# A change to a kernel

A Trainium2 kernel in Tile. Each change is traced through the code before it is run; then its result is given, and at the end why.

## The inputs

From the reference program:

~~~python
D_MODEL = 1024
BATCH = 1
SEQ = 2048
DEPTH = 1
CTX_LEN = 256
GRID_W = 64
ROPE_THETA = 10000.0
Q_BLOCK = 128
LN_EPS = 1e-5
RMS_EPS = 1e-6
SUBLN_EPS = 1e-5
MLA_HEADS = 8
MLA_NOPE = 64
MLA_ROPE = 32
MLA_V = 64
MLA_Q_LORA = 384
MLA_KV_LORA = 256
MLA_WIDTH = MLA_HEADS * MLA_V
MLA_SCALE = (MLA_NOPE + MLA_ROPE) ** -0.5
DIFF_HEADS = 4
DIFF_HD = 64
DIFF_WIDTH = DIFF_HEADS * 2 * DIFF_HD
DIFF_SCALE = DIFF_HD ** -0.5
IN_SPLITS = (
    MLA_Q_LORA,
    MLA_KV_LORA,
    MLA_ROPE,
    MLA_WIDTH,
    DIFF_WIDTH,
    DIFF_WIDTH,
    DIFF_WIDTH,
    DIFF_WIDTH,
    2 * D_MODEL,
)
N_IN = sum(IN_SPLITS)
IN_OFFSETS = tuple(int(o) for o in np.cumsum(IN_SPLITS)[:-1])
ALPHA = (2 * DEPTH) ** 0.25
BETA = (8 * DEPTH) ** -0.25
kernel_name = "hybrid_mla_diffattn_dit_layer"
_drawn_inputs = setup_inputs
def setup_inputs(seed: int = 0) -> dict:
    key = jax.random.key(seed)
    ks = jax.random.split(key, 20)
    nrm = lambda k, shape, s: jax.random.normal(k, shape, jnp.float32) * s
    L, D = DEPTH, D_MODEL
    return {
        "x": nrm(ks[0], (BATCH, SEQ, D), 1.0),
        "c": nrm(ks[1], (BATCH, D), 1.0),
        "ctx": nrm(ks[2], (BATCH, CTX_LEN, D), 1.0),
        "c_ctx": nrm(ks[3], (D,), 1.0),
        "w_mod": nrm(ks[4], (L, D, 3 * D), 0.5 * D ** -0.5),
        "b_mod": nrm(ks[5], (L, 3 * D), 0.01),
        "w_in": nrm(ks[6], (L, D, N_IN), D ** -0.5),
        "mla_q_norm": 1.0 + nrm(ks[7], (L, MLA_Q_LORA), 0.01),
        "mla_kv_norm": 1.0 + nrm(ks[8], (L, MLA_KV_LORA), 0.01),
        "w_uq": nrm(ks[9], (L, MLA_Q_LORA, MLA_HEADS * (MLA_NOPE + MLA_ROPE)), MLA_Q_LORA ** -0.5),
        "w_ukv": nrm(ks[10], (L, MLA_KV_LORA, MLA_HEADS * (MLA_NOPE + MLA_V)), MLA_KV_LORA ** -0.5),
        "diff_lambda": nrm(ks[11], (L, 4, DIFF_HD), 0.1),
        "diff_subln": 1.0 + nrm(ks[12], (L, 2 * DIFF_HD), 0.01),
        "w_oa": nrm(ks[13], (L, MLA_WIDTH, D), BETA * MLA_WIDTH ** -0.5),
        "w_ob": nrm(ks[14], (L, DIFF_WIDTH, D), BETA * DIFF_WIDTH ** -0.5),
        "w_out": nrm(ks[15], (L, D, D), BETA * D ** -0.5),
        "ln_g": 1.0 + nrm(ks[16], (L, D), 0.01),
        "ln_b": nrm(ks[17], (L, D), 0.01),
    }
def setup_inputs(seed=0):
    import zlib
    import numpy as np
    out = dict(_drawn_inputs(seed))
    spreads = {}
    factors = {'ctx': 8.0,
     'c_ctx': 8.0,
     'b_mod': 8.0,
     'mla_q_norm': 8.0,
     'mla_kv_norm': 8.0,
     'w_uq': 8.0,
     'w_ukv': 6.794,
     'diff_lambda': 8.0,
     'diff_subln': 64.0,
     'w_oa': 6.748,
     'ln_g': 31.871,
     'ln_b': 32.84,
     'w_ob': 3.148}
    for name, (base, spread) in spreads.items():
        noise = np.random.default_rng([zlib.crc32(name.encode()), seed]).standard_normal(out[name].shape)
        drawn = base * np.exp(spread * noise) if base else spread * noise
        out[name] = __import__('jax').numpy.asarray(drawn.astype(out[name].dtype))
    for name, factor in factors.items():
        out[name] = (out[name] * factor).astype(out[name].dtype)
    return out
~~~

## The kernel

This version passes the check below. Parts that the changes do not touch are left out, as marked.

~~~python
import math
from contextlib import ExitStack
import concourse.bass as bass
import concourse.tile as tile
from concourse import mybir
from concourse.masks import make_identity
from concourse._compat import with_exitstack
F32 = mybir.dt.float32
F32R = mybir.dt.float32r
F16 = mybir.dt.float16
I32 = mybir.dt.int32
AF = mybir.ActivationFunctionType
ALU = mybir.AluOpType
PSUM = bass.MemoryType.PSUM
DRAM = bass.MemoryType.DRAM
P = 128
D = 1024
NL = 2048
NC = 256
NT = NL + NC
KT = D // P
NKT = NT // P
H = 8
G = 4
LN_EPS = 1e-5
RMS_EPS = 1e-6
SUB_EPS = 1e-5
MLA_SCALE = 96.0 ** -0.5
DIFF_SCALE = 64.0 ** -0.5
LAM_INIT = 0.8 - 0.6 * math.exp(0.0)
ALPHA = 2.0 ** 0.25
PSC = 16384.0
# ... lines 33 to 39 stand in the diff
MASK16 = [i ^ 16 for i in range(32)]
@with_exitstack
def layer_kernel(ctx: ExitStack, tc: tile.TileContext, x, c, ctxt, c_ctx, w_mod, b_mod, w_in,
                 mla_q_norm, mla_kv_norm, w_uq, w_ukv, diff_lambda, diff_subln, w_oa, w_ob, w_out,
                 ln_g, ln_b, rope_m, rope_d, out):
    nc = tc.nc
    pe, dve, act, pool, sp = nc.tensor, nc.vector, nc.scalar, nc.gpsimd, nc.sync
    LQ = act
    x, ctxt = x[0], ctxt[0]
    w_mod, b_mod, w_in, w_uq, w_ukv = w_mod[0], b_mod[0], w_in[0], w_uq[0], w_ukv[0]
    w_oa, w_ob, w_out = w_oa[0], w_ob[0], w_out[0]
    out = out[0]
    cp = ctx.enter_context(tc.tile_pool(name="consts", bufs=1))
    dr = ctx.enter_context(tc.tile_pool(name="scratch", bufs=1, space=DRAM))
    def dram(name, shape, dt):
        return dr.tile(shape, dt, tag=name, name=name)
    hT_s = [dram(f"hT{b}", [P, 2, KT, 512], F32) for b in range(2)]
    cq_s = [dram(f"cq{t}", [P, NL], F32) for t in range(3)]
    ckv_s = [dram(f"ckv{t}", [P, NT], F32) for t in range(2)]
    qn_s = [dram(f"qn{t}", [P, 2, NL], F32) for t in range(4)]
    qr_s = [dram(f"qr{t}", [P, 2, NL], F32) for t in range(2)]
    kn_s = [dram(f"kn{t}", [P, 2, NT], F32) for t in range(4)]
    kr_s = dram("kr", [32, 2, NT], F32)
    v_s = [dram(f"v{t}", [P, NT], F32) for t in range(4)]
# ... lines 64 to 73 stand in the diff
    ones = cp.tile([P, P], F32, tag="ones", name="ones")
    pool.memset(ones, 1.0)
    def split(t32, hi, lo, eng_hi=act, eng_lo=dve):
        if eng_hi is act:
            act.copy(hi, t32)
        else:
            eng_hi.tensor_copy(hi, t32)
        eng_lo.tensor_tensor(lo, t32, hi.bitcast(F32) if hi.dtype == F32R else hi, op=ALU.subtract)
    def mm3(ps, w, m, first, last):
        (wh, wl), (mh, ml) = w, m
        pe.matmul(ps, wh, mh, start=first, stop=False)
# ... lines 85 to 94 stand in the diff
        dve.tensor_tensor(q, q, r, op=ALU.mult)
        return q
    def row_rsqrt(tp, ps_pool, tag, sqs, cnt, eps, n):
        m = n // P
        pss = ps_pool.tile([P, 512], F32, tag=tag, name="pss")
        for t in range(m):
            for k, s2 in enumerate(sqs):
                pe.matmul(pss[:, t:t + 1], s2[:, t * P:(t + 1) * P], ones[:, 0:1], start=(k == 0), stop=(k == len(sqs) - 1))
        ms = tp.tile([P, 4], F32, tag="ms", name="ms", bufs=1)
        dve.tensor_scalar(ms[:, :m], pss[:, :m], 1.0 / cnt, eps, op0=ALU.mult, op1=ALU.add)
        pr = ps_pool.tile([P, 512], F32, tag=tag, name="prow")
        for t0 in range(0, m, 2):
            r = rsqrt(tp, ms[:, t0:t0 + 2], 2)
            for t in range(2):
                pe.transpose(pr[:, (t0 + t) * P:(t0 + t + 1) * P], r[:, t:t + 1].broadcast_to((P, P)), ident)
        return pr[:, :n]
    def rdma(o, i):
        sp.dma_start(o.bitcast(F32) if o.dtype == F32R else o, i.bitcast(F32) if i.dtype == F32R else i)
    cols = cp.tile([P, 22], F32, tag="cols", name="cols")
    s1 = cp.tile([P, KT, 2], F32, tag="s1", name="s1")
    shf = cp.tile([P, KT, 2], F32, tag="shf", name="shf")
    sc = cp.tile([P, KT, 2], F32, tag="sc", name="sc")
    lamc = cp.tile([P, 4], F32, tag="lamc", name="lamc")
    subc = cp.tile([P, 1], F32, tag="subc", name="subc")
    vmax = cp.tile([P, 2, 36], F32, tag="vmax", name="vmax")
    pool.memset(vmax, 0.0)
    vsc = cp.tile([P, 4], F32, tag="vsc", name="vsc")
# ... lines 122 to 129 stand in the diff
        hf_p = st.enter_context(tc.tile_pool(name="pxf", bufs=2, side="right"))
        mst = ExitStack()
        sp0 = mst.enter_context(tc.tile_pool(name="pm0", bufs=1))
        mp = mst.enter_context(tc.tile_pool(name="pm1", bufs=8))
        cc = sp0.tile([P, 2, KT], F32, tag="cc", name="cc")
        sp.dma_start(cc[:, 0, :], c[0].rearrange("(p j) -> p j", j=KT))
        sp.dma_start(cc[:, 1, :], c_ctx.rearrange("(p j) -> p j", j=KT))
        th = sp0.tile([P, 2, KT], F32, tag="th", name="th")
        act.activation(th, cc, AF.Tanh, scale=0.5)
        dve.scalar_tensor_tensor(th, th, 1.0, cc, op0=ALU.add, op1=ALU.mult)
        dve.tensor_scalar(sc.rearrange("p j i -> p i j"), th, 0.5, None, op0=ALU.mult)
        rows = sp0.tile([22, P], F32, tag="rows", name="rows")
        act.dma_start(rows[0:16, :], b_mod[0:2048].rearrange("(r p) -> r p", p=P))
        act.dma_start(rows[16:19, :], mla_q_norm[0].rearrange("(r p) -> r p", p=P))
        act.dma_start(rows[19:21, :], mla_kv_norm[0].rearrange("(r p) -> r p", p=P))
        act.dma_start(rows[21:22, :], diff_subln)
        pr = ps_t.tile([P, 512], F32, tag="pt", name="pr")
        pe.transpose(pr[:, :22], rows, ident[:22, :22])
        act.copy(cols, pr[:, :22])
        dve.tensor_scalar(subc, cols[:, 21:22], 1.0 - LAM_INIT, None, op0=ALU.mult)
        lb = sp0.tile([P, 4, 64], F32, tag="lb", name="lb")
        act.dma_start(lb, diff_lambda[0].rearrange("a b -> (a b)").partition_broadcast(P))
# ... lines 152 to 154 left out
        dve.tensor_reduce(lsum, lpr, axis=mybir.AxisListType.X, op=ALU.add)
        lex = sp0.tile([P, 4], F32, tag="lex", name="lex")
        act.activation(lex[:, 0:2], lsum, AF.Exp)
        dve.tensor_tensor(lamc[:, 0:1], lex[:, 1:2], lex[:, 0:1], op=ALU.subtract)
        dve.tensor_scalar(lamc[:, 0:1], lamc[:, 0:1], -LAM_INIT, None, op0=ALU.add)
        dve.scalar_tensor_tensor(lamc[:, 1:2], lamc[:, 0:1], -1.0, lamc[:, 0:1], op0=ALU.mult, op1=ALU.max)
        dve.tensor_scalar(lamc[:, 1:2], lamc[:, 1:2], float(NT), 1.0, op0=ALU.mult, op1=ALU.add)
        dve.tensor_scalar(lamc[:, 2:3], lamc[:, 1:2].bitcast(I32), -math.log(2.0) * 2.0 ** -23,
                          math.log(2.0) * (127 + 15) - 0.15, op0=ALU.mult, op1=ALU.add)
        wm = w_mod.rearrange("(p j) n -> p j n", j=KT)
        mrow = sp0.tile([2, 2048], F32, tag="mrow", name="mrow")
        pm = ps_t.tile([P, 512], F32, tag="pt", name="pm")
        for q in range(8):
            cs = slice(q * 256, (q + 1) * 256)
            wmt = mp.tile([P, KT, 256], F32, tag="wmt", name="wmt")
            sp.dma_start(wmt, wm[:, :, cs])
            pq = ps_p.tile([2, 512], F32, tag="pp", name="pq")
            for j in range(KT):
                pe.matmul(pq[:, :256], sc[:, j, :], wmt[:, j, :], start=(j == 0), stop=(j == KT - 1))
            act.copy(mrow[:, cs], pq[:, :256])
            for t in range(2 * q, 2 * q + 2):
                pe.transpose(pm[:, 2 * t:2 * t + 2], mrow[:, t * P:(t + 1) * P], ident[:2, :2])
        pmv = pm[:, :32].rearrange("p (t i) -> p t i", i=2)
        dve.tensor_tensor(shf, pmv[:, 0:8, :], cols[:, 0:8].unsqueeze(2).broadcast_to((P, 8, 2)), op=ALU.add)
# ... lines 179 to 190 stand in the diff
            i = 0 if lat else 1
            n = 512 if lat else 256
            src = x[(bi - 1) * 512:bi * 512, :] if lat else ctxt
            xt = []
            for r in range(n // P):
                t = xp.tile([P, D], F32, tag="xt", name="xt")
                sp.dma_start(t, src[r * P:(r + 1) * P, :])
                xt.append(t)
            hb = []
            for jj in range(4):
                slot = 0 if not lat else 1 + (bi - 1) % 2
                h = hp.tile([P, 2, 2, n], F32R, tag=f"hT{slot}_{jj}", name=f"hT{bi}_{jj}")
                for a in range(2):
                    j = 2 * jj + a
                    pt = ps_t.tile([P, 512], F32, tag="pt", name="pt")
                    for r in range(n // P):
                        pe.transpose(pt[:, r * P:(r + 1) * P], xt[r][:, j * P:(j + 1) * P], ident)
                    hf = hf_p.tile([P, 512], F32, tag="hf", name="hf")
                    act.activation(h[:, 0, a, :], pt[:, :n], AF.Identity, bias=shf[:, j, i:i + 1], scale=s1[:, j, i:i + 1])
                    dve.tensor_scalar(hf[:, :n], pt[:, :n], s1[:, j, i:i + 1], shf[:, j, i:i + 1],
                                      op0=ALU.mult, op1=ALU.add)
                    (dve if a else pool).tensor_tensor(h[:, 1, a, :], hf[:, :n], h[:, 0, a, :].bitcast(F32), op=ALU.subtract)
                if bi >= 3:
                    rdma(hT_s[bi - 3][:, :, 2 * jj:2 * jj + 2, :], h)
                hb.append(h)
            hts[bi] = hb
        def weights(c0, m):
            raw = rp.tile([P, KT, P], F32, tag="raw", name="raw")
            sp.dma_start(raw[:, :, :m], wi[:, :, c0:c0 + m])
            w = [wp.tile([P, KT, P], F32R, tag=f"w{i}", name=f"w{i}") for i in range(2)]
            split(raw[:, :, :m], w[0][:, :, :m], w[1][:, :, :m], eng_lo=pool)
            return w
        def project(w, bi, m=P):
            n = 512 if bi > 0 else 256
            pp = ps_p.tile([P, 512], F32, tag="pp", name="pp")
            for j in range(KT):
                h = hts[bi][j // 2]
                mm3(pp[:m, :n], (w[0][:, j, :m], w[1][:, j, :m]), (h[:, 0, j % 2, :], h[:, 1, j % 2, :]),
                    j == 0, j == KT - 1)
# ... lines 230 to 246 left out
        def tiles_c():
            def done(dst, k_side):
                def f(bi, pp, n, k0, i0):
                    o = csp.tile([P, 512], F32, tag="o", name="o")
                    act.copy(o[:, :n], pp[:, :n])
                    c0 = k0 if k_side else i0
# ... lines 253 to 256 left out
        def tiles_qk(blocks):
            b0 = max(blocks[0], 1)
            td = sq.tile([P, 2, 1024], F32, tag="td", name="td", bufs=1)
            sp.dma_start(td, rope_d[:, :, (b0 - 1) * 512:(b0 + 1) * 512])
            def done(t):
                m = P if t >= 0 else 32
                def f(bi, pp, n, k0, i0):
                    s = sq.tile([P, 2, 512], F32R, tag="st", name="st")
                    src = pp
                    if bi > 0:
                        if t >= 0:
                            tb = td[:, :, (bi - b0) * 512:(bi - b0 + 1) * 512]
                        else:
                            tb = sq.tile([32, 2, 512], F32, tag="st", name="tbk")
                            sp.dma_start(tb, rope_m[0:32, :, i0:i0 + 512])
                        src = roped(tp, pp, m, 512, MASK16 if t >= 0 else MASK8, tb)
                    split(src[:m, :n], s[:m, 0, :n], s[:m, 1, :n])
                    if t < 0:
                        rdma(kr_s[:, :, k0:k0 + n], s[:m, :, :n])
                        return
                    for a in range(2):
                        sa = s[a * 64:(a + 1) * 64, :, :n]
                        if t < 4:
                            rdma(dk_s[t][:, :, a, k0:k0 + n].rearrange("l d n -> d l n"), sa)
                        else:
                            rdma(dq_s[t - 4][:, a, :, i0:i0 + n], sa)
                return f
            return ([(O_KR, 32, done(-1))] + [(O_DK + t * P, P, done(t)) for t in range(4)] +
                    [(O_DQ + t * P, P, done(4 + t)) for t in range(4)])
# ... lines 286 to 288 left out
        def tiles_v():
            def done(t):
                def f(bi, pp, n, k0, i0):
                    abs_max(1, t * 5 + bi, pp[:, :n])
                    o = csp.tile([P, 512], F32, tag="o", name="ov")
                    act.copy(o[:, :n], pp[:, :n])
                    sp.dma_start(dv_s[t][:, k0:k0 + n], o[:, :n])
                return f
            return [(O_DV + t * P, P, done(t)) for t in range(4)]
        def tiles_gates():
            def done(t):
                def f(bi, pp, n, k0, i0):
                    o = csp.tile([P, 512], F32, tag="o", name="o")
# ... lines 302 to 308 stand in the diff
        wkv = [bw.tile([P, 2, 1024], F32R, tag=f"wkv{i}", name=f"wkv{i}") for i in range(2)]
        def up_weights():
            for k in range(2):
                raw = rp.tile([P, D], F32, tag="raw", name="rawk")
                src = w_ukv[k * P:(k + 1) * P, :].rearrange("p (h d) -> p h d", h=H)
                sp.dma_start(raw[:, :512].rearrange("p (h d) -> p h d", h=H), src[:, :, 0:64])
                sp.dma_start(raw[:, 512:].rearrange("p (h d) -> p h d", h=H), src[:, :, 64:128])
                split(raw, wkv[0][:, k, :], wkv[1][:, k, :], eng_lo=pool)
            for k in range(3):
                raw = rp.tile([P, D], F32, tag="raw", name="rawq")
                src = w_uq[k * P:(k + 1) * P, :].rearrange("p (h d) -> p h d", h=H)
                sp.dma_start(raw[:, :512].rearrange("p (h d) -> p h d", h=H), src[:, :, 0:64])
                sp.dma_start(raw[:, 512:768].rearrange("p (h d) -> p h d", h=H), src[:, :, 64:96])
                split(raw[:, :768], wuq[0][:, k, :], wuq[1][:, k, :], eng_lo=pool)
        def normed(ui):
            lat = ui > 0
            k0, i0 = ui * 256, (ui - 1) * 256
            cn = []
            for lo_k, hi_k, src, c0 in ((3, 5, ckv_s, k0), (0, 3, cq_s, i0)):
# ... lines 328 to 330 left out
                cf = [bt.tile([P, 256], F32, tag="t", name="cf") for _ in range(nk)]
                s2 = []
                for k in range(nk):
                    sp.dma_start(cf[k], src[k][:, c0:c0 + 256])
                    s2.append(bt.tile([P, 256], F32, tag="t", name="s2"))
                    act.activation(s2[k], cf[k], AF.Square)
                r = row_rsqrt(bt, ps_t, "pt", s2, P * nk, RMS_EPS, 256)
                ck = []
                for k in range(nk):
                    if k % 2 == 0:
                        cp2 = xp.tile([P, 2, 2, 256], F32R, tag="xt", name="cn")
                    ck.append(cp2[:, :, k % 2, :])
                    dve.scalar_tensor_tensor(cf[k], cf[k], cols[:, 16 + lo_k + k:17 + lo_k + k], r,
                                             op0=ALU.mult, op1=ALU.mult)
                    split(cf[k], ck[k][:, 0, :], ck[k][:, 1, :], eng_lo=pool)
                cn.append(ck)
            return cn
        def up(ui, cn):
            lat = ui > 0
            k0, i0 = ui * 256, (ui - 1) * 256
            def two(wt, nk, ck, c0):
                pb = ps_b.tile([P, 2, 256], F32, tag="pb", name="pb")
                for a in range(2):
                    for k in range(nk):
                        cs = slice(c0 + a * P, c0 + (a + 1) * P)
# ... lines 356 to 360 left out
                s = sq.tile([P, 2, 2, 256], F32R, tag="st", name="kst")
# ... lines 362 to 378 left out
                s = sq.tile([P, 2, 2, 256], F32R, tag="st", name="qst")
# ... lines 380 to 388 left out
        def value_scale(kind):
# ... lines 390 to 392 left out
            pe.transpose(pvm[:, :P], vm[:, 0:1], ident)
# ... lines 394 to 398 left out
            pe.matmul(pvb[:, 0:2], ones[0:1, :], vrow[:, 0:2], start=True, stop=True)
            act.copy(vsc[:, 2 + kind:3 + kind], pvb[:, 0:1])
            dve.reciprocal(vsc[:, kind:kind + 1], vsc[:, 2 + kind:3 + kind])
        def residual_gate():
            for hf in range(2):
                ga = tp.tile([P, 512], F32, tag="t", name="ga")
                for q in range(4):
                    wmt = rp.tile([P, KT, P], F32, tag="raw", name="wmg")
                    sp.dma_start(wmt, wm[:, :, 2048 + (4 * hf + q) * P:2048 + (4 * hf + q + 1) * P])
                    gq = ga[:, q * P:(q + 1) * P]
                    for j in range(KT):
                        if j == 0:
                            dve.tensor_scalar(gq, wmt[:, j, :], sc[:, j, 0:1], None, op0=ALU.mult)
                        else:
                            dve.scalar_tensor_tensor(gq, wmt[:, j, :], sc[:, j, 0:1], gq, op0=ALU.mult, op1=ALU.add)
                pg = ps_t.tile([1, 512], F32, tag="pt", name="pg")
                pe.matmul(pg, ones[:, 0:1], ga, start=True, stop=True)
                grow = bt.tile([1, 512], F32, tag="tb", name="grow", bufs=2)
                sp.dma_start(grow, b_mod[2048 + hf * 512:2560 + hf * 512].rearrange("(o n) -> o n", o=1))
                dve.tensor_tensor(grow, pg, grow, op=ALU.add)
                dve.tensor_scalar(grow, grow, 0.25, None, op0=ALU.mult)
                sp.dma_start(gr_s[:, hf * 512:(hf + 1) * 512], grow)
        def run(tiles, blocks, ups=()):
            ups = list(ups)
            cn = normed(ups[0]) if ups else None
            for _ in paired(tiles, blocks):
                if ups:
                    nx = normed(ups[1]) if len(ups) > 1 else None
                    up(ups.pop(0), cn)
                    cn = nx
        for bi in range(3):
            build_h(bi)
        run(tiles_c(), (0, 1, 2))
        up_weights()
        run(tiles_qk((0, 1, 2)), (0, 1, 2), range(5))
        run(tiles_v(), (0, 1, 2))
        residual_gate()
        run(tiles_gates(), (1, 2))
# ... lines 437 to 459 stand in the diff
        def ldma(o, i):
            LQ.dma_start(o.bitcast(F32) if o.dtype == F32R else o, i.bitcast(F32) if i.dtype == F32R else i)
        def gate_units():
            for b in range(2, 4):
                hs = []
                for jj in range(4):
# ... lines 466 to 472 stand in the diff
                        raw = fr.tile([P, 4, P], F32, tag="raw", name="fraw")
                        LQ.dma_start(raw, wi[:, j0:j0 + 4, c0:c0 + P])
                        w = [fw.tile([P, 4, P], F32R, tag=f"w{i}", name=f"fw{i}") for i in range(2)]
                        split(raw, w[0], w[1], eng_lo=pool)
                        for j in range(j0, j0 + 4):
                            mm3(pp, (w[0][:, j - j0, :], w[1][:, j - j0, :]),
                                (hs[j // 2][:, 0, j % 2, :], hs[j // 2][:, 1, j % 2, :]), j == 0, j == KT - 1)
                    o = fo.tile([P, 512], F32, tag="fo", name="fo")
# ... lines 481 to 487 stand in the diff
        mark = [None]
        def after(ins):
            return tc.issue_after(ins) if ins is not None else ExitStack()
        def fill(n):
            acc[0] += n
            while acc[0] >= 1.0:
                with after(mark[0]), tc.high_priority(offset=-2000):
                    next(filler, None)
                acc[0] -= 1.0
        last = [None]
        def softmax_tile(qk, ks, scale, shift):
            s = spool.tile([P, NT], F32, tag="s", name="s")
            z = sm.tile([P, 4], F32, tag="z", name="z")
            for g in range(3):
                ps = ps_s.tile([P, 1024], F32, tag="ps", name="ps")
                for i, (qa, sel) in enumerate(qk):
                    ka = sel(ks[g])
                    for c0, n in ((0, 512), (512, 256)):
                        pe.matmul(ps[:, c0:c0 + n], qa, ka[:, c0:c0 + n], start=(i == 0), stop=(i == len(qk) - 1))
# ... lines 507 to 510 left out
            if isinstance(shift, float):
                dve.tensor_scalar(z[:, 0:1], z[:, 2:3], z[:, 2:3], 2.0 ** 40, op0=ALU.mult, op1=ALU.is_lt)
                last[0] = dve.scalar_tensor_tensor(z[:, 1:2], z[:, 0:1], shift, z[:, 2:3], op0=ALU.mult, op1=ALU.add).ins
                b = z[:, 1:2]
            elif shift is not None:
                dve.scalar_tensor_tensor(z[:, 0:1], z[:, 2:3], -1.0, z[:, 2:3], op0=ALU.mult, op1=ALU.min)
                dve.scalar_tensor_tensor(z[:, 0:1], z[:, 0:1], 2.0 ** -22, shift, op0=ALU.mult, op1=ALU.add)
                last[0] = dve.tensor_tensor(z[:, 1:2], z[:, 0:1], z[:, 2:3], op=ALU.add).ins
# ... lines 519 to 521 left out
        def new_pts():
            return [ptp.tile([P, 2, 9, 2, P], F16, tag="pt", name="pt") for _ in range(2)]
        def transposed(pts, i, s):
            for e in range(2):
# ... lines 526 to 528 left out
                pool.tensor_tensor(hl[:, 1], se, hl[:, 0], op=ALU.subtract)
                sp.dma_start_transpose(pts[e][:, :, :, i, :].rearrange("p l k q -> p (l k) q"),
                                       hl.rearrange("p l n -> p (l n)"))
        def av(pts, passes, dst, zis, parts):
            pz = ps_s.tile([P, 256], F32, tag="ps", name="pz")
            for i in range(2):
                pe.transpose(pz[:, i * P:(i + 1) * P], zis[i].broadcast_to((P, P)), ident)
            o = op_.tile([P, 256], F32, tag="o", name="o")
            act.copy(o, pz)
            po = ps_o.tile([P, 256], F32, tag="po", name="po")
            for kt in range(NKT):
                hi, lo = [pts[kt // 9][:, l, kt % 9].rearrange("p i q -> p (i q)") for l in range(2)]
                lst = passes(kt, hi, lo)
                for i, (w, m) in enumerate(lst):
                    pe.matmul(po, w, m, start=(kt == 0 and i == 0), stop=(kt == NKT - 1 and i == len(lst) - 1))
                if (kt + 1) * parts % NKT < parts and kt < NKT - 1:
                    yield
            dve.tensor_tensor(o, po, o, op=ALU.mult)
            LQ.dma_start(dst, o)
# ... lines 548 to 588 left out
        def load_k(kind, h):
            ks = []
            for g in range(3):
                k = kp.tile([P, 2, 768], F32R, tag="k", name="k")
                cs = slice(g * 768, (g + 1) * 768)
# ... lines 594 to 600 left out
        def load_v(kind, h):
            sv = vsc[:, kind:kind + 1]
            hl = [p16.tile([P, 2, 1152], F16, tag="hl", name="vhl") for _ in range(1 + kind)]
            for i in range(4):
                raw = vr.tile([P, 576], F32, tag="vr", name="vraw")
                cs = slice(i * 576, (i + 1) * 576)
# ... lines 607 to 612 left out
                else:
                    ldma(raw, dv_s[h][:, cs])
                    hi, lo = [hl[i // 2][:, l, (i % 2) * 576:(i % 2 + 1) * 576] for l in range(2)]
                    act.activation(hi, raw, AF.Identity, scale=sv)
                    dve.scalar_tensor_tensor(lo, raw, sv, hi, op0=ALU.mult, op1=ALU.subtract)
            vv = []
            for t in hl:
                vt = vp.tile([P, 2, 9, P], F16, tag="v", name="vt")
                sp.dma_start_transpose(vt.rearrange("p l k d -> p (l k) d"), t.rearrange("p l n -> p (l n)"))
                vv.append(vt)
            return vv if kind else vv[0].rearrange("p l k d -> p (l k) d")
        units = [(1, g, u) for g in range(G) for u in range(NL // 256)]
        units += [(0, h, u) for h in range(H) for u in range(NL // 256)]
# ... lines 626 to 630 left out
        for n_ in range(len(units) + LAG):
            soft = None
            if n_ < len(units):
# ... lines 634 to 638 left out
                pts, zis = new_pts(), []
                soft = (mla_soft if kind == 0 else diff_soft)(qt, ks, pts, zis)
                if n_ + 1 < len(units):
                    qn = load_q(*units[n_ + 1])
            parts = (2 if kind == 0 else 4)
            g = None
            if len(pend) == LAG or (soft is None and pend):
                g = pend.pop(0)(parts)
            for _ in range(parts):
                if soft is not None:
                    next(soft, None)
                if g is not None:
                    next(g, None)
                fill(FILL[kind] / parts)
            if soft is not None:
                def job(parts, kind=kind, h=h, u=u, vv=vv, pts=pts, zis=zis):
                    c0 = u * 256
                    if kind == 0:
                        def f(kt, hi, lo):
                            return [(vv[:, kt, :], hi), (vv[:, kt, :], lo)]
                        return av(pts, f, oa_s[h][:, :, c0:c0 + 256].rearrange("l d q -> (l d) q"), zis, parts)
# ... lines 660 to 773 stand in the diff
def _rope_tables():
    import numpy as np
    t = np.arange(NL)
    pos = [(t // 64).astype(np.float32), (t % 64).astype(np.float32)]
    def table(dim):
        half = dim // 2
        nf = half // 2
        inv = (np.float32(10000.0) ** (-np.arange(nf, dtype=np.float32) / np.float32(nf))).astype(np.float32)
        res = np.zeros((P, 2, NL), np.float32)
# ... lines 783 to 789 left out
def kernel(**inputs):
# ... lines 791 to 798 left out
    for name, a in given:
        a = _np.ascontiguousarray(a)
        arrays[f"in_{name}_dram"] = a
        args.append(nc.dram_tensor(f"in_{name}_dram", a.shape, _mybir.dt.from_np(a.dtype), kind="ExternalInput").ap())
    for i, (shape, dtype) in enumerate(_OUTS):
        dt = _mybir.dt.from_np(_np.dtype(dtype))
        args.append(nc.dram_tensor(f"out_{i}_dram", shape, dt, kind="ExternalOutput").ap())
# ... lines 806 to 809 left out
~~~

## The check

Each version is built for the chip and then run in the instruction-level simulator with its race detector on. The run must end, and the outputs must be finite and agree with the reference within bounds. A version can fail by a data race, a semaphore race, a deadlock, NaN or inf, wrong values, a read of memory that it has not written, or a refusal by the build. The simulator fills memory that was never written with NaN and refuses most reads of bytes that still belong to an earlier tile. Tile gives a tile its slot at its first write; tiles of one tag take their slots in the order in which the code first writes them, while other ready work may be reordered; a deadlock over slots is found when the kernel is built. The race detector takes semaphore waits and drains, with what follows from them, as order. Queue order serves between TensorE's matmuls and transposes, except in the row-tile case below; on another engine it does not order a compute instruction's write after an earlier compute instruction's read, whatever the distance. It also counts as data races, when nothing orders them, two engines on one PSUM bank and 32-partition quadrant, reads included; two matmuls from different row tiles of one tiling mode into one bank and quadrant; and two Pool instructions in which different Q7 cores both read or both write the same 16 partitions, the cores being counted from each operand's start partition. A wait on an engine's compute instruction covers its earlier compute instructions. Most reads of SBUF or PSUM bytes last written under another tensor's name are refused, padding included.

## Change 1, to the kernel above

~~~diff
--- before.py
+++ after.py
@@ -33,7 +33,8 @@
 LN_PSC = math.log(PSC)
 VSC = 16384.0
 ONE_T = False
-FILL = (0.2, 1.1)
+FILL = (0.22, 1.0)
+NG = 23
 O_CQ, O_CKV, O_KR, O_GA, O_DQ, O_DK, O_DV, O_GD, O_MG = (
     0, 384, 640, 672, 1184, 1696, 2208, 2720, 3232)
 MASK8 = [i ^ 8 for i in range(32)]
@@ -64,10 +65,10 @@
     dq_s = [dram(f"dq{g}", [64, 2, 2, NL], F32) for g in range(G)]
     dk_s = [dram(f"dk{g}", [2, 64, 2, NT], F32) for g in range(G)]
     dv_s = [dram(f"dv{g}", [P, NT], F32) for g in range(G)]
-    oa_s = [dram(f"oa{h}", [2, 64, NL], F32) for h in range(H)]
-    od_s = [dram(f"od{g}", [P, NL], F32) for g in range(G)]
-    gt_s = [dram(f"gt{t}", [P, NL], F32) for t in range(24)]
-    y_s = [dram(f"y{b}", [P, 2, KT, 512], F32) for b in range(4)]
+    oa_s = dram("oa", [H, 2, 64, NL], F32)
+    od_s = dram("od", [P, G, NL], F32)
+    gt_s = dram("gt", [P, 24, NL], F32)
+    y_s = dram("y", [P, NL // P, 2, KT, P], F32)
     gr_s = dram("gr", [1, D], F32)
     ident = cp.tile([P, P], F32, tag="ident", name="ident")
     make_identity(nc, ident)
@@ -85,10 +86,10 @@
         pe.matmul(ps, wh, ml, start=False, stop=False)
         pe.matmul(ps, wl, mh, start=False, stop=last)
     def rsqrt(tp, ms, n):
-        r = tp.tile([P, 2], F32, tag="rs", name="rs_r", bufs=3)[:, :n]
+        r = tp.tile([P, 8], F32, tag="rs", name="rs_r", bufs=3)[:, :n]
         act.activation(r, ms, AF.Sqrt)
         dve.reciprocal(r, r)
-        q = tp.tile([P, 2], F32, tag="rs", name="rs_q", bufs=3)[:, :n]
+        q = tp.tile([P, 8], F32, tag="rs", name="rs_q", bufs=3)[:, :n]
         dve.tensor_tensor(q, r, r, op=ALU.mult)
         dve.tensor_tensor(q, q, ms, op=ALU.mult)
         dve.tensor_scalar(q, q, -0.5, 1.5, op0=ALU.mult, op1=ALU.add)
@@ -122,8 +123,8 @@
     wi = w_in.rearrange("(j p) n -> p j n", p=P)
     with ExitStack() as st:
         ps_t = st.enter_context(tc.tile_pool(name="ppt", bufs=2, space=PSUM))
+        ps_b = st.enter_context(tc.tile_pool(name="ppb", bufs=2, space=PSUM))
         ps_p = st.enter_context(tc.tile_pool(name="ppp", bufs=4, space=PSUM))
-        ps_b = st.enter_context(tc.tile_pool(name="ppb", bufs=2, space=PSUM))
         rp = st.enter_context(tc.tile_pool(name="pwr", bufs=2, side="right"))
         wp = st.enter_context(tc.tile_pool(name="pww", bufs=2, side="right"))
         xp = st.enter_context(tc.tile_pool(name="px", bufs=5, side="right"))
@@ -179,12 +180,12 @@
         dve.tensor_tensor(s1, pmv[:, 8:16, :], cols[:, 8:16].unsqueeze(2).broadcast_to((P, 8, 2)), op=ALU.add)
         dve.tensor_scalar(s1, s1, 1.0, None, op0=ALU.add)
         mst.close()
-        hp = st.enter_context(tc.tile_pool(name="ph", bufs=1))
-        csp = st.enter_context(tc.tile_pool(name="pcs", bufs=2))
-        tp = st.enter_context(tc.tile_pool(name="pt_", bufs=4))
-        sq = st.enter_context(tc.tile_pool(name="pst", bufs=2))
         bw = st.enter_context(tc.tile_pool(name="bw", bufs=1))
         bt = st.enter_context(tc.tile_pool(name="bt", bufs=8))
+        sq = st.enter_context(tc.tile_pool(name="pst", bufs=2))
+        hp = st.enter_context(tc.tile_pool(name="ph", bufs=1))
+        tp = st.enter_context(tc.tile_pool(name="pt_", bufs=4))
+        csp = st.enter_context(tc.tile_pool(name="pcs", bufs=2))
         hts = {}
         def build_h(bi):
             lat = bi > 0
@@ -302,7 +303,7 @@
                     act.activation(o, pp, AF.Tanh, scale=0.5)
                     if t < 8:
                         dve.scalar_tensor_tensor(o, o, 1.0, pp, op0=ALU.add, op1=ALU.mult)
-                    sp.dma_start(gt_s[t][:, i0:i0 + 512], o)
+                    sp.dma_start(gt_s[:, t, i0:i0 + 512], o)
                 return f
             return [(O_GA + t * P if t < 4 else O_GD + (t - 4) * P, P, done(t)) for t in range(24)]
         wuq = [bw.tile([P, 3, 768], F32R, tag=f"wuq{i}", name=f"wuq{i}") for i in range(2)]
@@ -437,23 +438,25 @@
         for bi in (3, 4):
             build_h(bi)
         run(tiles_c(), (3, 4))
-        run(tiles_v() + tiles_qk((3, 4)), (3, 4), range(5, 9))
+        qk = tiles_qk((3, 4))
+        run(tiles_v() + qk[:4], (3, 4), range(5, 9))
         value_scale(0)
         value_scale(1)
+        run(qk[4:] + tiles_gates()[NG:], (3, 4))
     with ExitStack() as st:
         kp = st.enter_context(tc.tile_pool(name="ck", bufs=4))
+        qp_ = st.enter_context(tc.tile_pool(name="cq", bufs=2))
+        vr = st.enter_context(tc.tile_pool(name="cvr", bufs=2))
         vp = st.enter_context(tc.tile_pool(name="cv", bufs=3))
-        vr = st.enter_context(tc.tile_pool(name="cvr", bufs=2))
-        qp_ = st.enter_context(tc.tile_pool(name="cq", bufs=2))
+        sm = st.enter_context(tc.tile_pool(name="csm", bufs=12))
+        op_ = st.enter_context(tc.tile_pool(name="co", bufs=2))
         spool = st.enter_context(tc.tile_pool(name="cs", bufs=5))
         p16 = st.enter_context(tc.tile_pool(name="c16", bufs=4))
         ptp = st.enter_context(tc.tile_pool(name="cpt", bufs=4))
-        sm = st.enter_context(tc.tile_pool(name="csm", bufs=12))
-        op_ = st.enter_context(tc.tile_pool(name="co", bufs=2))
-        fh = st.enter_context(tc.tile_pool(name="fh", bufs=4))
-        fr = st.enter_context(tc.tile_pool(name="fr", bufs=3))
-        fw = st.enter_context(tc.tile_pool(name="fw", bufs=3))
-        fo = st.enter_context(tc.tile_pool(name="fo", bufs=1))
+        fh = st.enter_context(tc.tile_pool(name="fh", bufs=4, side="right"))
+        fr = st.enter_context(tc.tile_pool(name="fr", bufs=3, side="right"))
+        fw = st.enter_context(tc.tile_pool(name="fw", bufs=3, side="right"))
+        fo = st.enter_context(tc.tile_pool(name="fo", bufs=1, side="right"))
         ps_s = st.enter_context(tc.tile_pool(name="cps", bufs=3, space=PSUM))
         ps_o = st.enter_context(tc.tile_pool(name="cpo", bufs=1, space=PSUM))
         ps_f = st.enter_context(tc.tile_pool(name="cpf", bufs=1, space=PSUM))
@@ -466,7 +469,7 @@
                     h = fh.tile([P, 2, 2, 512], F32R, tag="h", name="fhT")
                     ldma(h, hT_s[b - 2][:, :, 2 * jj:2 * jj + 2, :])
                     hs.append(h)
-                for t in range(24):
+                for t in range(NG):
                     c0 = O_GA + t * P if t < 4 else O_GD + (t - 4) * P
                     pp = ps_f.tile([P, 512], F32, tag="pf", name="pf")
                     for j0 in range(0, KT, 4):
@@ -481,7 +484,7 @@
                     act.activation(o, pp, AF.Tanh, scale=0.5)
                     if t < 8:
                         dve.scalar_tensor_tensor(o, o, 1.0, pp, op0=ALU.add, op1=ALU.mult)
-                    LQ.dma_start(gt_s[t][:, b * 512:(b + 1) * 512], o)
+                    LQ.dma_start(gt_s[:, t, b * 512:(b + 1) * 512], o)
                     yield
         filler = gate_units()
         acc = [0.0]
@@ -660,114 +663,131 @@
                     def f(kt, hi, lo):
                         wh, wl = [vv[kt // 9][:, l, kt % 9, :] for l in range(2)]
                         return [(wh, hi), (wh, lo), (wl, hi)]
-                    return av(pts, f, od_s[h][:, c0:c0 + 256], zis, parts)
+                    return av(pts, f, od_s[:, h, c0:c0 + 256], zis, parts)
                 pend.append(job)
         for _ in filler:
             pass
     with ExitStack() as st:
-        wp = st.enter_context(tc.tile_pool(name="e1w", bufs=1))
-        rp = st.enter_context(tc.tile_pool(name="e1r", bufs=2))
-        up_ = st.enter_context(tc.tile_pool(name="e1u", bufs=16))
-        ip = st.enter_context(tc.tile_pool(name="e1i", bufs=2))
-        tp = st.enter_context(tc.tile_pool(name="e1t", bufs=8))
-        gp = st.enter_context(tc.tile_pool(name="e1m", bufs=3))
-        yp = st.enter_context(tc.tile_pool(name="e1y", bufs=3))
-        ps_y = st.enter_context(tc.tile_pool(name="e1p", bufs=3, space=PSUM))
-        ps_r = st.enter_context(tc.tile_pool(name="e1pr", bufs=2, space=PSUM))
-        wo = [wp.tile([P, KT, D], F32R, tag=f"wo{i}", name=f"wo{i}") for i in range(2)]
-        for k in range(KT):
-            raw = rp.tile([P, D], F32, tag="raw", name="rawo")
-            sp.dma_start(raw, (w_oa if k < 4 else w_ob)[(k % 4) * P:(k % 4 + 1) * P, :])
-            split(raw, wo[0][:, k, :], wo[1][:, k, :])
-        def gated(b):
-            cs = slice(b * 512, (b + 1) * 512)
-            us = []
+        wp = st.enter_context(tc.tile_pool(name="ew", bufs=1, side="right"))
+        rp = st.enter_context(tc.tile_pool(name="er", bufs=2, side="right"))
+        def load_split(tags, rows, gate):
+            w = []
             for k in range(KT):
-                gt = ip.tile([P, 512], F32, tag="g", name="g")
-                rdma(gt, gt_s[k][:, cs])
-                uf = tp.tile([P, 512], F32, tag="t", name="uf")
-                if k < 4:
-                    ab = ip.tile([P, 2, 512], F32, tag="ab", name="ab")
-                    for e in range(2):
-                        rdma(ab[e * 64:(e + 1) * 64], oa_s[2 * k + e][:, :, cs].rearrange("l d q -> d l q"))
-                    pool.tensor_tensor(uf, ab[:, 0, :], ab[:, 1, :], op=ALU.add)
-                    dve.tensor_tensor(uf, uf, gt, op=ALU.mult)
-                else:
-                    od = ip.tile([P, 512], F32, tag="od", name="od")
-                    rdma(od, od_s[k - 4][:, cs])
-                    s2 = tp.tile([P, 512], F32, tag="t", name="s2")
-                    act.activation(s2, od, AF.Square)
-                    r = row_rsqrt(tp, ps_r, "pr", [s2], P, SUB_EPS, 512)
-                    pool.tensor_tensor(uf, od, gt, op=ALU.mult)
-                    dve.scalar_tensor_tensor(uf, uf, subc, r, op0=ALU.mult, op1=ALU.mult)
-                u = up_.tile([P, 2, 512], F32R, tag="u", name="u")
-                split(uf, u[:, 0, :], u[:, 1, :])
-                us.append(u)
-            return us
-        nxt = gated(0)
-        for b in range(4):
-            cs = slice(b * 512, (b + 1) * 512)
-            us, nxt = nxt, (gated(b + 1) if b < 3 else None)
-            for t in range(KT):
-                mg = gp.tile([P, 2, 512], F32, tag="mg", name="mg")
-                for i in range(2):
-                    rdma(mg[:, i, :], gt_s[8 + 8 * i + t][:, cs])
-                py = ps_y.tile([P, 2, 512], F32, tag="py", name="py")
-                for i in range(2):
-                    for k in range(4):
-                        kk = 4 * i + k
-                        mm3(py[:, i, :], [w[:, kk, t * P:(t + 1) * P] for w in wo],
-                            (us[kk][:, 0, :], us[kk][:, 1, :]), k == 0, k == 3)
-                dve.scalar_tensor_tensor(mg, mg, 1.0, py, op0=ALU.add, op1=ALU.mult)
-                yf = tp.tile([P, 512], F32, tag="t", name="yf")
-                pool.tensor_tensor(yf, mg[:, 0, :], mg[:, 1, :], op=ALU.add)
-                y = yp.tile([P, 2, 512], F32R, tag="y", name="y")
-                split(yf, y[:, 0, :], y[:, 1, :])
-                rdma(y_s[b][:, :, t, :], y)
-    with ExitStack() as st:
-        wp = st.enter_context(tc.tile_pool(name="e2w", bufs=1))
-        rp = st.enter_context(tc.tile_pool(name="e2r", bufs=2))
+                raw = rp.tile([P, D], F32, tag="raw", name="rawe")
+                sp.dma_start(raw, rows(k))
+                if gate is not None:
+                    pool.tensor_tensor(raw, raw, gate, op=ALU.mult)
+                w.append([wp.tile([P, D], F32R, tag=f"{tags}{i}_{k}", name=f"{tags}{i}_{k}") for i in range(2)])
+                split(raw, w[k][0], w[k][1])
+            return w
+        with ExitStack() as s1_:
+            tp = s1_.enter_context(tc.tile_pool(name="e1t", bufs=4))
+            ip = s1_.enter_context(tc.tile_pool(name="e1i", bufs=2))
+            up_ = s1_.enter_context(tc.tile_pool(name="e1u", bufs=12))
+            gp = s1_.enter_context(tc.tile_pool(name="e1m", bufs=3))
+            yp = s1_.enter_context(tc.tile_pool(name="e1y", bufs=3))
+            ps_r = s1_.enter_context(tc.tile_pool(name="e1pr", bufs=1, space=PSUM))
+            ps_y = s1_.enter_context(tc.tile_pool(name="e1p", bufs=4, space=PSUM))
+            def gated(b):
+                cs = slice(b * 256, (b + 1) * 256)
+                od = ip.tile([P, G, 256], F32, tag="od", name="od")
+                rdma(od, od_s[:, :, cs])
+                gt = ip.tile([P, KT, 256], F32, tag="g", name="g", bufs=1)
+                rdma(gt, gt_s[:, 0:KT, cs])
+                s2 = ip.tile([P, G, 256], F32, tag="s2", name="s2", bufs=1)
+                act.activation(s2, od, AF.Square)
+                pss = ps_r.tile([P, 512], F32, tag="pss", name="pss")
+                for i in range(8):
+                    pe.matmul(pss[:, i:i + 1], s2[:, i // 2, (i % 2) * P:(i % 2 + 1) * P], ones[:, 0:1], start=True, stop=True)
+                ms = tp.tile([P, 8], F32, tag="ms", name="ms", bufs=1)
+                dve.tensor_scalar(ms, pss[:, :8], 1.0 / P, SUB_EPS, op0=ALU.mult, op1=ALU.add)
+                r = rsqrt(tp, ms, 8)
+                pr = ps_r.tile([P, G, 256], F32, tag="pr", name="prow")
+                for i in range(8):
+                    pe.transpose(pr[:, i // 2, (i % 2) * P:(i % 2 + 1) * P], r[:, i:i + 1].broadcast_to((P, P)), ident)
+                us = []
+                for k in range(KT):
+                    uf = tp.tile([P, 256], F32, tag="t", name="uf")
+                    if k < 4:
+                        ab = ip.tile([P, 2, 256], F32, tag="ab", name="ab")
+                        for e in range(2):
+                            rdma(ab[e * 64:(e + 1) * 64], oa_s[2 * k + e][:, :, cs].rearrange("l d q -> d l q"))
+                        pool.tensor_tensor(uf, ab[:, 0, :], ab[:, 1, :], op=ALU.add)
+                        dve.tensor_tensor(uf, uf, gt[:, k, :], op=ALU.mult)
+                    else:
+                        pool.tensor_tensor(uf, od[:, k - 4, :], gt[:, k, :], op=ALU.mult)
+                        dve.scalar_tensor_tensor(uf, uf, subc, pr[:, k - 4, :], op0=ALU.mult, op1=ALU.mult)
+                    u = up_.tile([P, 2, 256], F32R, tag="u", name="u")
+                    split(uf, u[:, 0, :], u[:, 1, :])
+                    us.append(u)
+                return us
+            wo = load_split("wo", lambda k: (w_oa if k < 4 else w_ob)[(k % 4) * P:(k % 4 + 1) * P, :], None)
+            nxt = gated(0)
+            for b in range(8):
+                cs = slice(b * 256, (b + 1) * 256)
+                us, nxt = nxt, (gated(b + 1) if b < 7 else None)
+                for t in range(KT):
+                    mg = gp.tile([P, 2, 256], F32, tag="mg", name="mg")
+                    rdma(mg, gt_s[:, 8 + t:24:8, cs])
+                    py = ps_y.tile([P, 2, 256], F32, tag="py", name="py")
+                    for i in range(2):
+                        for k in range(4):
+                            kk = 4 * i + k
+                            mm3(py[:, i, :], [w[:, t * P:(t + 1) * P] for w in wo[kk]],
+                                (us[kk][:, 0, :], us[kk][:, 1, :]), k == 0, k == 3)
+                    dve.scalar_tensor_tensor(mg, mg, 1.0, py, op0=ALU.add, op1=ALU.mult)
+                    yf = tp.tile([P, 256], F32, tag="t", name="yf")
+                    pool.tensor_tensor(yf, mg[:, 0, :], mg[:, 1, :], op=ALU.add)
+                    y = yp.tile([P, 2, 256], F32R, tag="y", name="y")
+                    split(yf, y[:, 0, :], y[:, 1, :])
+                    for l in range(2):
+                        rdma(y_s[:, 2 * b:2 * b + 2, l, t, :], y[:, l, :].rearrange("p (s q) -> p s q", q=P))
+                if b == 0:
+                    gb = rp.tile([P, D], F32, tag="gb", name="gb", bufs=1)
+                    rdma(gb, gr_s[0].partition_broadcast(P))
+                    wz = load_split("wz", lambda k: w_out[k * P:(k + 1) * P, :], gb)
         yp = st.enter_context(tc.tile_pool(name="e2y", bufs=3))
         xp = st.enter_context(tc.tile_pool(name="e2x", bufs=3))
+        cb = st.enter_context(tc.tile_pool(name="e2c", bufs=1))
+        sm = st.enter_context(tc.tile_pool(name="e2s", bufs=4))
         zp = st.enter_context(tc.tile_pool(name="e2z", bufs=3))
-        sm = st.enter_context(tc.tile_pool(name="e2s", bufs=4))
         ps_z = st.enter_context(tc.tile_pool(name="e2p", bufs=4, space=PSUM))
-        bc = wp.tile([P, 3, D], F32, tag="bc", name="bc")
-        rdma(bc[:, 0, :], gr_s[0].partition_broadcast(P))
-        sp.dma_start(bc[:, 1, :], ln_g[0].partition_broadcast(P))
-        sp.dma_start(bc[:, 2, :], ln_b[0].partition_broadcast(P))
-        wo = [wp.tile([P, KT, D], F32R, tag=f"wz{i}", name=f"wz{i}") for i in range(2)]
-        for k in range(KT):
-            raw = rp.tile([P, D], F32, tag="raw", name="rawz")
-            sp.dma_start(raw, w_out[k * P:(k + 1) * P, :])
-            split(raw, wo[0][:, k, :], wo[1][:, k, :])
-        for t in range(NL // P):
+        bc = cb.tile([P, 2, D], F32, tag="bc", name="bc")
+        sp.dma_start(bc[:, 0, :], ln_g[0].partition_broadcast(P))
+        sp.dma_start(bc[:, 1, :], ln_b[0].partition_broadcast(P))
+        NTT = NL // P
+        for t in range(NTT):
             y = yp.tile([P, 2, KT, P], F32R, tag="y", name="yt")
-            rdma(y[:, 0], y_s[t // 4][:, 0, :, (t % 4) * P:(t % 4 + 1) * P])
-            rdma(y[:, 1], y_s[t // 4][:, 1, :, (t % 4) * P:(t % 4 + 1) * P])
+            rdma(y, y_s[:, t])
             xt = xp.tile([P, D], F32, tag="x", name="xt")
             sp.dma_start(xt, x[t * P:(t + 1) * P, :])
             pz = ps_z.tile([P, 2, 512], F32, tag="pz", name="pz")
-            for k in range(KT):
-                for i, (yy, ww) in enumerate(((0, 0), (0, 1), (1, 0))):
-                    for n in range(2):
-                        pe.matmul(pz[:, n, :], y[:, yy, k, :], wo[ww][:, k, n * 512:(n + 1) * 512],
-                                  start=(k == 0 and i == 0), stop=(k == KT - 1 and i == 2))
             z = zp.tile([P, D], F32, tag="z", name="z")
-            dve.tensor_tensor(z, pz.rearrange("p a n -> p (a n)"), bc[:, 0, :], op=ALU.mult)
-            dve.scalar_tensor_tensor(z, xt, ALPHA, z, op0=ALU.mult, op1=ALU.add)
             bs = sm.tile([P, 2, 6], F32, tag="bs", name="bs")
-            for i in range(2):
-                dve.bn_stats(bs[:, i, :], z[:, i * 512:(i + 1) * 512])
+            halves = ((0, 1),) if t < NTT - 1 else ((0,), (1,))
+            for ns in halves:
+                for k in range(KT):
+                    for i, (yy, ww) in enumerate(((0, 0), (0, 1), (1, 0))):
+                        for n in ns:
+                            pe.matmul(pz[:, n, :], y[:, yy, k, :], wz[k][ww][:, n * 512:(n + 1) * 512],
+                                      start=(k == 0 and i == 0), stop=(k == KT - 1 and i == 2))
+                c0, c1 = ns[0] * 512, (ns[-1] + 1) * 512
+                dve.scalar_tensor_tensor(z[:, c0:c1], xt[:, c0:c1], ALPHA, pz.rearrange("p a n -> p (a n)")[:, c0:c1],
+                                         op0=ALU.mult, op1=ALU.add)
+                for n in ns:
+                    dve.bn_stats(bs[:, n, :], z[:, n * 512:(n + 1) * 512])
             mv = sm.tile([P, 2], F32, tag="mv", name="mv")
             dve.bn_aggr(mv, bs)
             ve = sm.tile([P, 1], F32, tag="ve", name="ve")
             dve.tensor_scalar(ve, mv[:, 1:2], LN_EPS, None, op0=ALU.add)
             r = rsqrt(sm, ve, 1)
-            dve.tensor_scalar(z, z, mv[:, 0:1], r, op0=ALU.subtract, op1=ALU.mult)
-            pool.tensor_tensor(z, z, bc[:, 1, :], op=ALU.mult)
-            pool.tensor_tensor(z, z, bc[:, 2, :], op=ALU.add)
-            sp.dma_start(out[t * P:(t + 1) * P, :], z)
+            for n in range(2):
+                zn = z[:, n * 512:(n + 1) * 512]
+                dve.tensor_scalar(zn, zn, mv[:, 0:1], r, op0=ALU.subtract, op1=ALU.mult)
+                eng = dve if t == NTT - 1 and n == 1 else pool
+                eng.tensor_tensor(zn, zn, bc[:, 0, n * 512:(n + 1) * 512], op=ALU.mult)
+                eng.tensor_tensor(zn, zn, bc[:, 1, n * 512:(n + 1) * 512], op=ALU.add)
+                sp.dma_start(out[t * P:(t + 1) * P, n * 512:(n + 1) * 512], zn)
 _INS = ['x', 'c', 'ctx', 'c_ctx', 'w_mod', 'b_mod', 'w_in', 'mla_q_norm', 'mla_kv_norm', 'w_uq', 'w_ukv',
         'diff_lambda', 'diff_subln', 'w_oa', 'w_ob', 'w_out', 'ln_g', 'ln_b']
 _OUTS = [((1, NL, D), 'float32')]
~~~

### Trace

**Step 1. The hunks in order.**
- Constants: `FILL` goes to (0.22, 1.0) and `NG = 23` is new.
- DRAM scratch: `oa_s`, `od_s`, `gt_s`, `y_s` become single tensors. `y_s` is [P, 16, 2, 8, 128].
- `rsqrt`: tag `rs` tiles widen from 2 to 8 columns.
- First phase: PSUM pools `ppt`/`ppb`/`ppp` and the left SBUF pools are reordered.
- Gates: stores go to `gt_s[:, t, ...]`.
- Run list: `qk` is split 4/5 around `value_scale`, and gate tile 23 is added for blocks 3 and 4.
- Attention: pools are reordered, with `fh`, `fr`, `fw`, `fo` on the right. `gate_units` covers t < 23.
- Tail: the two phases are merged, with weights in `ew`/`er` on the right. Blocks are 256 wide, with `e1t` 4, `e1u` 12, `e1m` 3, `e1p` 4. The gate is folded into `w_out`, and the last output tile is halved.

**Step 2. Is every byte of `gt_s` written?** `run(tiles_gates(), (1, 2))` writes t = 0..23 for tokens 0..1023. `gate_units` writes t = 0..22 for b = 2, 3, tokens 1024..2047. `tiles_gates()[NG:]` is the one entry t = 23, run on blocks 3 and 4. That entry stores `gt_s[:, t, i0:i0 + 512]`, so the last plane is complete.

**Step 3. Does the split of `qk` lose work?** The list is KR, DK0..3, DQ0..3. `qk[:4]` is KR and DK0..2, and `qk[4:]` is the other five. `value_scale` needs the maxima from `tiles_v` and the ups, the last of them in the run before it. That run has 8 tiles for 4 ups. The body of `paired` is left out. The printed first run fits 5 ups into 9 tiles, which agrees with one yield per tile or per pair rounded up; either gives at least 4 here.

**Step 4. Index maps of the tail.** `gt_s[:, 8 + t:24:8, cs]` gives planes 8+t and 16+t. At t = 0 these are 8 and 16, at t = 7 they are 15 and 23, matching the old `8 + 8 * i + t`. The `y_s` write for b puts token b·256 + s·128 + q at tile 2b+s, and `rdma(y, y_s[:, t])` reads exactly that tile. At b = 7 the tiles are 14 and 15. The map holds.

**Step 5. Folded gate.** `gb` holds `gr_s` broadcast over partitions, and `raw * gate` scales the columns of `w_out`. So `pz` already carries the factor that `bc[:, 0]` used to apply, and `ALPHA * xt + pz` is the old `z`. `gb` is loaded before `load_split` reads it.

**Step 6. SBUF space in the first half of the tail, in bytes.** Right: 32 weight tiles × 4096 = 131072, `raw` 8192, `gb` 4096, sum 143360. Left: `t` 4096, `ms` 32, `rs` 96, `od` 8192, `g` 8192, `s2` 4096, `ab` 4096, `u` 24576, `mg` 6144, `y` 6144, sum 65664. Constants, padded to 32 bytes, come to 1696. The total is 210720. The Trainium skill's SBUF page gives about 208 KiB usable, so about 2,100 bytes remain. It fits.

**Step 7. PSUM.** `pss` takes 1 bank, `pr` (4 KiB) 2, and `py` 4 × 1, making 7 of 8. In one `py` bank, group i = 1 opens with `start` only after group i = 0 has closed. The skill's PSUM page says such a start clears bits and not data, so the finished half survives. `scalar_tensor_tensor` with `pr` has one PSUM input, which is legal. On the last output tile, halves 0 and 1 lie in different banks, so reading one while TensorE fills the other is clean.

**Step 8. Do the reduced slot counts still let the block loop turn?** `nxt = gated(0)` writes 8 `u` tiles, leaving 4 of 12. At b = 0 the line `us, nxt = nxt, (gated(b + 1) if b < 7 else None)` traces `gated(1)` ahead of the t loop.
- `gated(1)`, k = 0..3: the `u` tiles take the last 4 slots, and their `uf` tiles are released after `split`.
- k = 4: `u = up_.tile(...)` is the 13th. It needs one of block 0's `us`, each of which is read at every t up to t = 7.
- Block 1's own k = 0..3 tiles are read later still.

So the 13th `u` waits for matmuls of t = 7 in block 0. Those matmuls stand later in the code but do not read block 1, and ready work may be moved forward. The question is whether they can all become ready.

**Step 9. What block 0's loop needs meanwhile.** `uf` and `yf` share tag `t` of `e1t`, with 4 slots. For k = 4..7 of `gated(1)`, `pool.tensor_tensor(uf, od[:, k - 4, :], gt[:, k, :], op=ALU.mult)` first writes four `uf` tiles, filling all 4 slots. Each is released only after `split(uf, u[:, 0, :], u[:, 1, :])`, which needs the `u` slot of Step 8. `yf` of t = 0 is the next first write under that tag. Order within a tag is code order, so it cannot go ahead of them.

Now block 0 by hand:
- t = 0, 1, 2: `mg` fills its 3 slots. The matmuls fill `py` 0, 1, 2, and `scalar_tensor_tensor(mg, mg, 1.0, py)` runs and frees them. `pool.tensor_tensor(yf, mg[:, 0, :], mg[:, 1, :])` for t = 0 has no `t` slot, so `mg` 0 is not released.
- t = 3: the matmuls fill the fourth `py` slot. The DMA into `mg` needs a fourth `mg` slot, which waits for `yf` of t = 0. This `py` stays held.
- t = 4, 5, 6: the matmuls take the three freed `py` slots, and their `mg` tiles wait behind t = 3.
- t = 7: the matmul needs a fifth `py` slot at this point, but t = 3..6 hold all four.

**Step 10. Can the ring be cut anywhere?** The ring is: t = 7 matmul → `py` of t = 3 → `mg` of t = 3 → `yf` of t = 0 → `uf` of k = 4 in block 1 → `u` of k = 4 → `us` of block 0 → t = 7 matmul. No other tile returns a slot to `t`: `ms` and `rs` have their own tags. The `u` slots of block 0, for i = 1 as well, are all read at t = 7. The ring therefore stands on every schedule, one `py` slot short. The old text had 16 `u` slots, so block 1's eight `u` tiles fitted beside block 0's and the ring had no such link.

**Step 11. Remaining places.** The `wz` load at b = 0 comes after the t loop and adds no slot to the ring. The last-tile work splits `z` and `bs` into disjoint columns. Neither opens an earlier failure.

**Step 12. Weighing.** Values, indices and space hold as far as they are printed. The slot cycle of Steps 8 to 10 is certain and is found when the kernel is built, before any simulated access. The forecast is a deadlock over the tags `u`, `t`, `mg` and `py`.

Verdict before the run: it deadlocks (chance of passing: 6 in 100).

### Result

The version deadlocked.

~~~text
DeadlockException: Deadlock detected!
Tile mg_24232 (needed by I-24233, InstDMACopy from kernel.py::113) is waiting for a slot of tag 'mg' (without tag= or offset=, a tile's tag is its name) of pool 'e1m' (bufs=3); all of that tag's slots are held by mg_24127, mg_24162, mg_24197.
Tile ab_24518 (needed by I-24519, InstDMACopy from kernel.py::113) is waiting for a slot of tag 'ab' (without tag= or offset=, a tile's tag is its name) of pool 'e1i' (bufs=2); all of that tag's slots are held by ab_24500, ab_24509.
Tile u_24106 (needed by I-24107, InstTensorCopy from kernel.py::79) is waiting for a slot of tag 'u' (without tag= or offset=, a tile's tag is its name) of pool 'e1u' (bufs=12); all of that tag's slots are held by u_23979, u_23988, u_23997, u_24006, u_24012, u_24018, u_24024, u_24030, u_24073, u_24082, u_24091, u_24100.
Tile g_24841 (needed by I-24842, InstDMACopy from kernel.py::113) is waiting for a slot of tag 'g' (without tag= or offset=, a tile's tag is its name) of pool 'e1i' (bufs=1); all of that tag's slots are held by g_24467.
Tile od_25213 (needed by I-25214, InstDMACopy from kernel.py::113) is waiting for a slot of tag 'od' (without tag= or offset=, a tile's tag is its name) of pool 'e1i' (bufs=2); all of that tag's slots are held by od_24465, od_24839.
Tile yf_24155 (needed by I-24156, InstTensorTensor from kernel.py::740) is waiting for a slot of tag 't' of pool 'e1t' (bufs=4); all of that tag's slots are held by uf_24103, uf_24109, uf_24115, uf_24121.
Tile py_24374 (needed by I-24375, InstMatmult from kernel.py::85) is waiting for a slot of tag 'py' (without tag= or offset=, a tile's tag is its name) of pool 'e1p' (bufs=4); all of that tag's slots are held by py_24234, py_24269, py_24304, py_24339.
Tile prow_24864 (needed by I-24865, InstMatmult from kernel.py::707) is waiting for a slot of tag 'pr' of pool 'e1pr' (bufs=1); all of that tag's slots are held by prow_24490.
[cut]
~~~

## Trying a fix

Steps 8 to 10 found it: yf_24155 waits on tag t, held by uf_24103 to uf_24121; u_24106 finds 12 slots full; mg_24232 and py_24374 finish the ring. A tag of its own for yf cuts it for 1024 bytes, where four more u slots would need 8192.

~~~diff
--- before.py
+++ after.py
@@ -737,5 +737,5 @@
                                 (us[kk][:, 0, :], us[kk][:, 1, :]), k == 0, k == 3)
                     dve.scalar_tensor_tensor(mg, mg, 1.0, py, op0=ALU.add, op1=ALU.mult)
-                    yf = tp.tile([P, 256], F32, tag="t", name="yf")
+                    yf = tp.tile([P, 256], F32, tag="yf", name="yf", bufs=1)
                     pool.tensor_tensor(yf, mg[:, 0, :], mg[:, 1, :], op=ALU.add)
                     y = yp.tile([P, 2, 256], F32R, tag="y", name="y")
~~~

The t loop of a block then needs only mg, py, yf, y and its own us, and none of those waits for the next block's uf. It ends and frees block 0's u slots, so gated(1) can go on. The space total becomes 210720 + 1024 = 211744 of about 212,800 bytes, leaving about 1,100. The message is cut, and races or wrong values behind the deadlock were never run; the printed maps and PSUM groups look sound, so a pass is likely. Chance of passing: 87 in 100.

The patched version passed the check.

The run confirms that a `yf` slot outside tag `t` cuts the ring, and that races and values behind the deadlock hold for the check; it was not run on a chip. The patch cures the fault. It gives up 1024 bytes, and with `bufs=1` each `yf` waits for the previous one's `split`. By the code, a fifth `py` slot in the free PSUM bank would cut the ring too, untested.

## Why change 1 failed

The deciding rule is that Tile first-writes the tiles of one tag in code order, so a tile of the next block can stand ahead of one that the current block needs. It is a rule of Tile's slot allocation. Before the change, `e1u` had 16 slots, room for two blocks' `u` tiles, so the prefetched `uf` tiles never waited for slots that the current block held.

On a chip. The build stops while the instructions are being ordered, so no program exists and nothing reaches a chip.

The trace in hindsight. Steps 8 to 10 decided it and match the message.

Before the change `e1t` also had 8 slots, against 4 after it. Whether 12 `u` slots with 8 `t` slots would have locked was not run.

Step 3 rested partly on the left-out body of `paired`. The pass of the patched version settles that doubt, together with `gt_s`, the index maps, the fit in SBUF and the gate folding, for the simulator.

To carry over. When a change cuts slot counts in a loop that prefetches the next block ahead of the current one, check each tag shared by prefetch and consumer: if the prefetch can fill it while waiting on slots the consumer must free, follow the ring through every tag.
